# A change to a kernel

A Trainium2 kernel in Tile. Each change is traced through the code before it is run; then its result is given, and at the end why.

## The inputs

From the reference program:

~~~python
D_MODEL = 1024
BATCH = 1
SEQ = 512
DEPTH = 2
CHUNK = 128
RET_HEADS = 4
RET_QK_DIM = 128
RET_V_DIM = 256
RET_QK_WIDTH = RET_HEADS * RET_QK_DIM
RET_V_WIDTH = RET_HEADS * RET_V_DIM
GMLP_GROUPS = 4
GMLP_WIDTH = D_MODEL
GMLP_GROUP_DIM = GMLP_WIDTH // GMLP_GROUPS
POOL_WINDOWS = (2, 4, 8, 16)
POOL_GROUPS = 4
POOL_WIDTH = D_MODEL
POOL_GROUP_DIM = POOL_WIDTH // POOL_GROUPS
N_BRANCH = 3
BRANCH_WIDTH = D_MODEL
D_FF = 4 * D_MODEL
N_MOD = 6
ROPE_BASE = 10000.0
EPS = 1e-6
SPLITS = (RET_QK_WIDTH, RET_QK_WIDTH, RET_V_WIDTH, RET_V_WIDTH,
          GMLP_WIDTH, GMLP_WIDTH, POOL_WIDTH, N_BRANCH * D_MODEL)
D_IN = 2 * RET_QK_WIDTH + 2 * RET_V_WIDTH + 2 * GMLP_WIDTH + POOL_WIDTH + N_BRANCH * D_MODEL
kernel_name = "hybrid_retention_gmlp_pool_adaln"
_drawn_inputs = setup_inputs
def setup_inputs(seed: int = 0) -> dict:
    key = jax.random.key(seed)
    ks = jax.random.split(key, 20)
    f32 = jnp.float32
    nrm = lambda k, shape, s: jax.random.normal(k, shape, f32) * s
    return {
        "x": nrm(ks[0], (BATCH, SEQ, D_MODEL), 1.0),
        "c": nrm(ks[1], (BATCH, D_MODEL), 1.0),
        "positions": jnp.broadcast_to(jnp.arange(SEQ, dtype=jnp.int32), (BATCH, SEQ)),
        "w_ada": nrm(ks[2], (DEPTH, D_MODEL, N_MOD * D_MODEL), 0.5 * D_MODEL ** -0.5),
        "b_ada": nrm(ks[3], (DEPTH, N_MOD * D_MODEL), 0.01),
        "norm1": 1.0 + nrm(ks[4], (DEPTH, D_MODEL), 0.02),
        "norm2": 1.0 + nrm(ks[5], (DEPTH, D_MODEL), 0.02),
        "w_in": nrm(ks[6], (DEPTH, D_MODEL, D_IN), D_MODEL ** -0.5),
        "ws_gmlp": nrm(ks[7], (DEPTH, GMLP_GROUPS, CHUNK, CHUNK), CHUNK ** -0.5),
        "bs_gmlp": 1.0 + nrm(ks[8], (DEPTH, GMLP_GROUPS, CHUNK), 0.1),
        "vnorm_gmlp": 1.0 + nrm(ks[9], (DEPTH, GMLP_WIDTH), 0.02),
        "w_pool": nrm(ks[10], (DEPTH, POOL_GROUPS, POOL_GROUP_DIM, POOL_GROUP_DIM), POOL_GROUP_DIM ** -0.5),
        "b_pool": nrm(ks[11], (DEPTH, POOL_GROUPS, POOL_GROUP_DIM), 0.01),
        "pool_scale": 1.0 + nrm(ks[12], (DEPTH, POOL_WIDTH), 0.1),
        "w_branch": nrm(ks[13], (DEPTH, N_BRANCH, BRANCH_WIDTH, D_MODEL), BRANCH_WIDTH ** -0.5),
        "w_out": nrm(ks[14], (DEPTH, D_MODEL, D_MODEL), D_MODEL ** -0.5),
        "w_ff1": nrm(ks[15], (DEPTH, D_MODEL, D_FF), D_MODEL ** -0.5),
        "w_ff2": nrm(ks[16], (DEPTH, D_FF, D_MODEL), D_FF ** -0.5),
        "final_norm": 1.0 + nrm(ks[17], (D_MODEL,), 0.02),
    }
def setup_inputs(seed=0):
    import zlib
    import numpy as np
    out = dict(_drawn_inputs(seed))
    spreads = {}
    factors = {'norm1': 6.361,
     'norm2': 4.578,
     'bs_gmlp': 3.589,
     'vnorm_gmlp': 8.0,
     'b_pool': 43.646,
     'pool_scale': 2.786,
     'final_norm': 8.36}
    for name, (base, spread) in spreads.items():
        noise = np.random.default_rng([zlib.crc32(name.encode()), seed]).standard_normal(out[name].shape)
        drawn = base * np.exp(spread * noise) if base else spread * noise
        out[name] = __import__('jax').numpy.asarray(drawn.astype(out[name].dtype))
    for name, factor in factors.items():
        out[name] = (out[name] * factor).astype(out[name].dtype)
    return out
~~~

## The kernel

This version passes the check below. Parts that the changes do not touch are left out, as marked.

~~~python
import math
from contextlib import ExitStack
import numpy as np
import concourse.bass as bass
import concourse.bacc as bacc
import concourse.tile as tile
from concourse import mybir
from concourse.bass_utils import run_bass_kernel_spmd
F32 = mybir.dt.float32
F32R = mybir.dt.float32r
I32 = mybir.dt.int32
AF = mybir.ActivationFunctionType
ALU = mybir.AluOpType
P = 128
D = 1024
S = 512
KB = D // P
DEPTH = 2
H = 4
NCH = S // P
EPS = 1e-6
WINDOWS = (2, 4, 8, 16)
PAD = 16
DFF = 4096
OFF_Q, OFF_K, OFF_V, OFF_G = 0, 512, 1024, 2048
OFF_U, OFF_VS, OFF_P, OFF_GATE = 3072, 4096, 5120, 6144
SH1, SC1, GT1, SH2, SC2, GT2 = range(6)
V_BADA = 0
V_N1 = V_BADA + DEPTH * 48
V_N2 = V_N1 + DEPTH * KB
V_FN = V_N2 + DEPTH * KB
V_VN = V_FN + KB
V_BP = V_VN + DEPTH * KB
V_PS = V_BP + DEPTH * KB
V_END = V_PS + DEPTH * KB
C_INVF = 0
C_SIGN = 1
C_RC = 2
C_END = C_RC + 4 * PAD
LOOKAHEAD = 2
UNIT_BUFS = 4
BIG_BUFS = 31
HT = S // 2
FORMS = {"W1a": (0, 0), "W1b": (0, S), "S1": (1, 0), "S2": (1, S), "S3": (2, 0), "S4": (2, S), "W2b": (3, 0)}
ORDERED = {kb: "mid" for kb in range(2, KB - 2)} | {KB - 2: "last", KB - 1: None}
HALVES = (slice(0, S // 2), slice(S // 2, S))
def two_pi_parts(n):
    from decimal import Decimal, getcontext
    getcontext().prec = 60
    rest = Decimal("6.28318530717958647692528676655900576839433879875021164")
    parts = []
    for _ in range(n):
        e = math.floor(math.log2(abs(float(rest)))) - 11
        q = int((rest / (Decimal(2) ** e)).to_integral_value())
        part = Decimal(q) * (Decimal(2) ** e)
        parts.append(float(part))
        rest -= part
    return parts
def shape_constants():
    c = np.zeros((P, C_END), np.float64)
    half = P // 2
    inv = 10000.0 ** (-np.arange(half) / half)
    c[:, C_INVF] = np.concatenate([inv, inv])
    c[:half, C_SIGN] = 1.0
    c[half:, C_SIGN] = -1.0
    for i, w in enumerate(WINDOWS):
        c[:, C_RC + i * PAD:C_RC + (i + 1) * PAD] = 1.0 / np.minimum(np.arange(1, PAD + 1), w)
    dec = np.zeros((P, H, S), np.float64)
    j = np.arange(P)[:, None]
    t = np.arange(S)[None, :]
    for h in range(H):
        gamma = 1.0 - 2.0 ** (-5.0 - h)
        dec[:, h] = np.where(t >= j, gamma ** np.maximum(t - j, 0), 0.0) * P ** -0.5
    return c.astype(np.float32), dec.astype(np.float32)
class Split:
    def __init__(self, pool, name):
        self.pool, self.name = pool, name
        self.t = {}
    def part(self, which, kb):
        key = (which, kb // 2)
        if key not in self.t:
            self.t[key] = self.pool.tile([P, 2, S], F32R, tag="b4", name=f"{self.name}_{which}{kb // 2}")
        return self.t[key][:, kb % 2, :]
    def hi(self, kb):
        return self.part("hi", kb)
    def lo(self, kb):
        return self.part("lo", kb)
    def two(self, which, k2):
        self.part(which, 2 * k2)
        return self.t[which, k2]
class Weights:
    def __init__(self, hi, lo):
        self.t = hi, lo
    def part(self, i, o, n):
        return self.t[i][:, o:o + n]
    def hi(self, o, n=P):
        return self.part(0, o, n)
    def lo(self, o, n=P):
        return self.part(1, o, n)
class Halved:
    def __init__(self, b, act):
        self.b, self.act = b, act
        self.sums = {}
    def add(self, p, f=None):
        b = self.b
        if f is None:
            f = []
            for k2 in (p, p + KB // 4):
                f.append(b.b4("f32"))
                hi, lo = (self.act.two(w, k2).bitcast(F32) for w in ("hi", "lo"))
                b.ttn(f[-1], hi, lo, ALU.add)
        upper, lower = f
        r11, r12, r21, r22 = upper[:, :, :HT], upper[:, :, HT:], lower[:, :, :HT], lower[:, :, HT:]
        raws = [b.b4("tsum").rearrange("p a (k s) -> p a k s", k=2) for _ in range(2)]
        t1, t2, t3, t4 = (raws[i // 2][:, i % 2] for i in range(4))
        b.ttn(t1, r12, r11, ALU.subtract)
        b.ttn(t2, r22, t1, ALU.subtract)
        b.ttn(t3, r22, r12, ALU.subtract)
        b.ttn(t4, r21, t2, ALU.subtract)
        for names, raw in zip((("T1", "T2"), ("T3", "T4")), raws):
            hi, lo = (b.big.tile([P, 2, 2, HT], F32R, tag="b4", name=b.name("tpart")) for _ in range(2))
            b.act(hi, raw, AF.Copy)
            b.ttn(lo, raw, hi.bitcast(F32), ALU.subtract)
            for i, n in enumerate(names):
                self.sums[n, p] = [t[:, i] for t in (hi, lo)]
    def parts(self, name, j):
        if name[0] == "R":
            kb = j + (0 if name[1] == "1" else KB // 2)
            tok = HALVES[int(name[2]) - 1]
            return self.act.hi(kb)[:, tok], self.act.lo(kb)[:, tok]
        return tuple(t[:, j % 2, :] for t in self.sums[name, j // 2])
class Builder:
    def __init__(self, tc, ctx, ins, out, wstream, order):
# ... lines 134 to 138 left out
        self.const = ctx.enter_context(tc.tile_pool(name="const", bufs=1))
        self.big = ctx.enter_context(tc.tile_pool(name="big", bufs=BIG_BUFS))
        self.wraw = ctx.enter_context(tc.tile_pool(name="wraw", bufs=4))
        self.whl = ctx.enter_context(tc.tile_pool(name="whl", bufs=UNIT_BUFS))
        self.sums = ctx.enter_context(tc.tile_pool(name="sums", bufs=1))
        self.dram = ctx.enter_context(tc.tile_pool(name="dram", bufs=1, space=bass.MemoryType.DRAM))
        self.tmp = ctx.enter_context(tc.tile_pool(name="tmp", bufs=8))
        self.psum = ctx.enter_context(tc.tile_pool(name="psum", bufs=6, space=bass.MemoryType.PSUM))
        self.seeded = ctx.enter_context(tc.tile_pool(name="seeded", bufs=2, space=bass.MemoryType.PSUM))
        self.n_t = 0
    def in_order(self):
        e = mybir.EngineType
        return self.tc.manual_schedule(engines={e.PE, e.DVE, e.Activation})
    def name(self, s):
        self.n_t += 1
        return f"{s}_{self.n_t}"
    def tt(self, s="t", dt=F32):
        return self.tmp.tile([P, PAD + S], dt, tag="t", name=self.name(s))[:, :S]
    def padded(self, s):
        return self.tmp.tile([P, PAD + S], F32, tag="t", name=self.name(s))
    def bank(self):
        return self.psum.tile([P, S], F32, tag="ps", name=self.name("ps"))
    def ubank(self):
        return self.seeded.tile([P, S], F32, tag="us", name=self.name("us"))
    def b4(self, s):
        return self.big.tile([P, 2, S], F32, tag="b4", name=self.name(s))
    def stt(self, out, in0, sc, op0, in1, op1):
        self.nc.vector.scalar_tensor_tensor(out, in0, sc, in1, op0, op1)
    def ttn(self, out, a, b, op):
        self.nc.vector.tensor_tensor(out, a, b, op)
    def act(self, out, in_, f, **k):
        self.nc.scalar.activation(out, in_, f, **k)
    def split(self, sp, kb, src):
        self.act(sp.hi(kb), src, AF.Copy)
        self.ttn(sp.lo(kb), src, sp.hi(kb).bitcast(F32), ALU.subtract)
    def load_raw(self, key, early=False):
        i = len(self.order)
        self.order.append(key)
        if early:
            raw = self.b4("raw").rearrange("p a s -> p (a s)")
        else:
            raw = self.wraw.tile([P, D], F32, tag="raw", name=self.name("raw"))
        self.nc.sync.dma_start(out=raw, in_=self.wstream[i])
        return raw
    def unit(self):
        return tuple(self.whl.tile([P, D], F32R, tag="w" + w, name=self.name("w" + w)) for w in ("hi", "lo"))
    def split_unit(self, src):
        n = src.shape[-1]
        hi, lo = self.unit()
        self.act(hi[:, :n], src, AF.Copy)
        self.ttn(lo[:, :n], src, hi[:, :n].bitcast(F32), ALU.subtract)
        return Weights(hi, lo)
    def load_unit(self, key, early=False):
        raw = self.load_raw(key, early)
        def mod():
            _, l, m, kb = key
            acc = self.acc[l][:, m * KB + kb:m * KB + kb + 1]
            self.nc.vector.tensor_tensor_reduce(out=raw, in0=raw, in1=self.cact, scale=0.5, scalar=0.0,
                                                op0=ALU.mult, op1=ALU.add, accum_out=acc)
            self.finish_mod(l, m, kb)
        def parts(between=None):
            if between is None:
                return self.split_unit(raw)
            hi, lo = self.unit()
            self.act(hi, raw, AF.Copy)
            between()
            return Weights(hi, lo), lambda: self.ttn(lo, raw, hi.bitcast(F32), ALU.subtract)
        return mod if key[0] == "mod" else parts
    def load_pair(self, keys):
# ... lines 208 to 210 left out
        def make(group):
            if group == 0:
                return self.split_unit(r1)
            if group == 1:
                s = self.sums.tile([P, D], F32, tag="sum", name=self.name("sum"))
# ... lines 216 to 224 left out
        return make
    def vec(self, base, l, kb):
        c = base + l * KB + kb
        return self.vecs[:, c:c + 1]
    def finish_mod(self, l, m, kb):
        eng = self.nc.gpsimd if l == 0 and m in (SC1, SH1) else self.nc.vector
        acc = self.acc[l][:, m * KB + kb:m * KB + kb + 1]
        res = self.mod[l][:, m * KB + kb:m * KB + kb + 1]
        b = self.vecs[:, V_BADA + l * 48 + m * KB + kb:V_BADA + l * 48 + m * KB + kb + 1]
        if m in (SC1, SC2):
            g = self.vec(V_N1 if m == SC1 else V_N2, l, kb)
            eng.tensor_scalar(res, acc, b, g, ALU.add, ALU.mult)
            eng.tensor_tensor(res, res, g, ALU.add)
        elif m == GT1:
            eng.tensor_scalar(res, acc, b, 0.5, ALU.add, ALU.mult)
        else:
            eng.tensor_tensor(res, acc, b, ALU.add)
    def modv(self, l, m, kb):
        return self.mod[l][:, m * KB + kb:m * KB + kb + 1]
    def step(self, keys, fn, mods=0, ordered=None):
        self.steps.append((list(keys), fn, mods, ordered))
    def step_pending(self, keys, following):
        k, make = self.pending
        self.step(k + list(keys), make(following), ordered="first")
    def run(self, mod_queue):
        pieces = []
        for keys, fn, mods, _ in self.steps:
            for k in keys:
                pieces += [(k, g) for g in range(4)] if k[0] == "pair" else [(k, None)]
            pieces += [(mod_queue.pop(0), None) for _ in range(min(mods, len(mod_queue)))]
        assert not mod_queue
        pos = made = used = 0
# ... lines 257 to 305 left out
                def form(name):
                    load_until(base + ready.get(name, 2))
                    group, o = FORMS[name]
                    w = got[k, group]
                    return w.hi(o, S), w.lo(o, S)
# ... lines 311 to 319 left out
        load_until(len(pieces))
    def mm3(self, ps, whi, wlo, ahi, alo, start, stop, weights_stationary=True, loose=False):
        mm = self.nc.tensor.matmul
        pairs = ((whi, ahi), (whi, alo), (wlo, ahi)) if weights_stationary else \
            ((whi, ahi), (wlo, ahi), (whi, alo))
        for i, (w, a) in enumerate(pairs):
            l, r = (w, a) if weights_stationary else (a, w)
            mm(ps, lhsT=l, rhs=r, start=start and i == 0, stop=stop and i == 2, skip_group_check=loose)
    def a_unit(self, w, act, kbs=range(KB), c0=0, width=P, ps=None, koff=0, tok=slice(0, S)):
        ps = self.bank() if ps is None else ps
        kbs = list(kbs)
        for i, kb in enumerate(kbs):
            o = (koff + i) * width + c0
            self.mm3(ps[:, tok], w.hi(o), w.lo(o), act.hi(kb)[:, tok], act.lo(kb)[:, tok],
                     i == 0, i == len(kbs) - 1)
        return ps
# ... lines 336 to 339 left out
        def product(ps, w, m, start):
            if w in hooks:
                hooks[w]()
            hi, lo = form(w)
            for j in range(KB // 2):
                o = slice(j * P, (j + 1) * P)
                self.mm3(ps, hi[:, o], lo[:, o], *mov.parts(m, j), start and j == 0, j == KB // 2 - 1, loose=True)
# ... lines 347 to 360 left out
    def setup(self):
        nc, const, ins = self.nc, self.const, self.ins
# ... lines 363 to 365 left out
        self.vecs = const.tile([P, V_END], F32, name="vecs")
        nc.sync.dma_start(out=self.vecs, in_=ins["vecs"])
        self.cc = const.tile([P, C_END], F32, name="cc")
        self.ones_d = const.tile([P, P], F32, name="ones_d")
        nc.vector.memset(self.ones_d, 1.0 / D)
        self.one_row = const.tile([1, P], F32, name="one_row")
# ... lines 372 to 374 left out
        self.ones_h = const.tile([P, P], F32, name="ones_h")
        nc.vector.memset(self.ones_h, 1.0 / 256)
        self.cos = const.tile([P, S], F32, name="cos")
        self.sin = const.tile([P, S], F32, name="sin")
        self.acc = [const.tile([P, 48], F32, name=f"acc{l}") for l in range(DEPTH)]
        self.mod = [const.tile([P, 48], F32, name=f"mod{l}") for l in range(DEPTH)]
        self.cact = const.tile([P, D], F32, name="cact")
# ... lines 382 to 386 left out
    def load_x(self):
# ... lines 388 to 393 left out
        nc.tensor.matmul(ms, lhsT=self.ones_d, rhs=self.eps8, start=True, stop=False)
        for kb in range(KB):
            t = self.const.tile([P, S], F32, name=f"x{kb}")
            nc.sync.dma_start(out=t, in_=self.ins["xT"][kb * P:(kb + 1) * P, :])
            self.x.append(t)
            sq = self.tt("sq")
            self.act(sq, t, AF.Square)
            if kb % 2 == 0:
                first = sq
                continue
            self.ttn(sq, first, sq, ALU.add)
            nc.tensor.matmul(ms, lhsT=self.ones_d, rhs=sq, start=False, stop=kb == KB - 1)
        for _ in range(4):
            nc.tensor.matmul(warm, lhsT=self.ones_d, rhs=self.eps8, start=True, stop=True)
    def late_consts(self):
        nc, ins = self.nc, self.ins
        self.tc.keep_in_program_order(nc.sync.dma_start(out=self.cc, in_=ins["consts"]))
        self.posi = self.tmp.tile([P, PAD + S], I32, tag="t", name="posi")[:, :S]
        self.tc.keep_in_program_order(nc.sync.dma_start(out=self.posi, in_=ins["positions"].partition_broadcast(P)))
    def rotary_tables(self):
        nc = self.nc
        C = two_pi_parts(5)
        MAGIC = 1.5 * 2.0 ** 23
        v = nc.vector
        r, n1, n2, n3 = self.tt("rot"), self.tt("rot"), self.tt("rot"), self.tt("rot")
        v.tensor_copy(r, self.posi)
        v.tensor_scalar(r, r, self.cc[:, C_INVF:C_INVF + 1], None, ALU.mult)
        def rnd(n, s):
            v.tensor_scalar(n, r, 1.0 / (2 * math.pi * s), MAGIC, ALU.mult, ALU.add)
            v.tensor_scalar(n, n, MAGIC, float(s), ALU.subtract, ALU.mult)
        def sub(n, c):
            self.stt(r, n, -c, ALU.mult, r, ALU.add)
        rnd(n1, 2.0 ** 22)
        sub(n1, C[0]); sub(n1, C[1])
# ... lines 428 to 434 left out
        v.tensor_scalar(r, r, 3.1415925, -3.1415925, ALU.min, ALU.max)
        self.stt(n1, r, -1.0, ALU.mult, r, ALU.max)
        v.tensor_scalar(n1, n1, -1.0, math.pi / 2, ALU.mult, ALU.add)
        v.tensor_scalar(n2, r, self.cc[:, C_SIGN:C_SIGN + 1], None, ALU.mult)
        self.act(self.cos, n1, AF.Sin)
        self.act(self.sin, n2, AF.Sin)
    def rsqrt(self, ms, out):
        n = ms.shape[-1]
        y, q = self.tt("rs")[:, :n], self.tt("rq")[:, :n]
        self.act(y, ms, AF.Abs_reciprocal_sqrt)
        self.ttn(q, ms, y, ALU.mult)
        self.stt(q, q, -0.5, ALU.mult, y, ALU.mult)
        self.stt(out, q, 1.5, ALU.add, y, ALU.mult)
    def norm_begin(self):
        self.ntot = None
        self.rstd = self.b4("rstd")[:, 0, :]
        self.tc.keep_in_program_order(self.nc.scalar.preload_act_table(AF.Abs_reciprocal_sqrt))
    def norm_add(self, kb, tok=slice(0, S)):
        sq = self.tt("sq")[:, tok]
        self.act(sq, self.x[kb][:, tok], AF.Square)
        if kb == 0:
            self.ntot = self.b4("ntot")[:, 0, :]
            self.nsq0 = sq
        elif kb == 1:
            self.stt(self.ntot, self.nsq0, KB * EPS, ALU.add, sq, ALU.add)
        elif kb < KB - 1:
            self.ttn(self.ntot[:, tok], self.ntot[:, tok], sq, ALU.add)
        else:
            return sq
    def norm_block(self, h, l, sc, sh, kbs, tok=slice(0, S), between=None, keep=None):
        ts = [self.tt("nt")[:, tok] for _ in kbs]
        for kb, t in zip(kbs, ts):
            self.norm_high(h, l, sc, sh, kb, tok, t)
            if keep is not None:
                self.act(keep(kb)[:, tok], t, AF.Identity, bias=self.modv(l, sh, kb))
        for i, (kb, t) in enumerate(zip(kbs, ts)):
            if between is not None and i == len(ts) - 1:
                between()
            self.norm_low(h, l, sh, kb, tok, t)
    def norm_high(self, h, l, sc, sh, kb, tok, t):
        self.stt(t, self.x[kb][:, tok], self.modv(l, sc, kb), ALU.mult, self.rstd[:, tok], ALU.mult)
        self.act(h.hi(kb)[:, tok], t, AF.Identity, bias=self.modv(l, sh, kb))
    def norm_low(self, h, l, sh, kb, tok, t):
        self.stt(h.lo(kb)[:, tok], t, self.modv(l, sh, kb), ALU.add, h.hi(kb)[:, tok].bitcast(F32), ALU.subtract)
    def layer(self, l):
        nc = self.nc
        h = Split(self.big, f"h{l}")
        yret = Split(self.big, f"yret{l}")
        ysgu = Split(self.big, f"ysgu{l}")
        ypool = Split(self.big, f"ypool{l}")
        pooled = Split(self.big, f"pool{l}")
        mrg = Split(self.big, f"mrg{l}")
        st = {}
        merged = {}
        def win(col):
            return ("A", "w_in", l, None, 0, col)
        def v_mm1(w, kb, t, n):
            self.mm3(st["vps"][2 * t + n], w.hi(n * S, S), w.lo(n * S, S),
                     h.hi(kb)[:, t * P:(t + 1) * P], h.lo(kb)[:, t * P:(t + 1) * P],
                     kb == 0, kb == KB - 1, weights_stationary=False)
        def v_mm(w, kb, ts):
            for t in ts:
                for n in range(2):
                    v_mm1(w, kb, t, n)
        def v_last():
            st["v"] = self.dram.tile([NCH, P, D], F32, tag="v", name=self.name("v"))
            for t in range(NCH):
                vt = self.b4("v")
                for n in range(2):
                    self.act(vt[:, n, :], st["vps"][2 * t + n], AF.Copy)
                nc.sync.dma_start(out=st["v"][t], in_=vt.rearrange("p a s -> p (a s)"))
        def v_startup(kb):
            def f(w, mod1=None, mod2=None, wnext=None, tail=None):
                if kb == 0:
                    st["vps"] = [self.ubank() if i < 2 else self.bank() for i in range(2 * NCH)]
                    h0, h1 = HALVES
                    ms, rs = self.ms0, self.rstd
                    t = self.tt("nt")[:, h0]
                    def ready():
                        self.rsqrt(ms[:, h0], rs[:, h0])
                        self.norm_high(h, l, SC1, SH1, 0, h0, t)
                    w, low = w(ready)
                    low()
                    self.norm_low(h, l, SH1, 0, h0, t)
                    self.rsqrt(ms[:, h1], rs[:, h1])
                    self.norm_block(h, l, SC1, SH1, (0,), h1, mod1)
                    banks = [(t, n) for t in range(NCH) for n in range(2)]
                    for half in (banks[:4], banks[4:]):
                        for i in range(3):
                            for t, n in half:
                                a = (h.hi if i < 2 else h.lo)(0)[:, t * P:(t + 1) * P]
                                nc.tensor.matmul(st["vps"][2 * t + n], lhsT=a,
                                                 rhs=w.part(1 if i == 1 else 0, n * S, S),
                                                 start=i == 0, stop=False)
                    mod2()
                    return wnext(lambda: None)
                else:
                    t = self.tt("nt")
                    self.norm_high(h, l, SC1, SH1, kb, slice(0, S), t)
                    w, low = w
                    low()
                    if mod1 is not None:
                        mod1()
                    self.norm_low(h, l, SH1, kb, slice(0, S), t)
                got = None
                if mod2 is not None:
                    mod2()
                    got = wnext(lambda: None)
                if tail is not None:
                    tail()
                v_mm(w, kb, range(NCH))
                if kb == KB - 1:
                    v_last()
                return got
            return f
        def v_following(i, units, between=None):
            if i == 0:
                st["vps"] = [None] * (2 * NCH)
            elif i == 2:
                return self.norm_block(h, l, SC1, SH1, (2,))
            self.norm_block(h, l, SC1, SH1, (0, 1), HALVES[i], between)
            def group(kb, t, n):
                def f():
                    if kb == 0:
                        st["vps"][2 * t + n] = self.ubank() if t == 0 else self.bank()
                    v_mm1(units[kb], kb, t, n)
                return f
            return [group(kb, t, n) for kb in range(2) for t in (2 * i, 2 * i + 1) for n in range(2)]
        def v_step(kb):
            def f(w):
                if kb < KB - 1:
                    self.norm_block(h, l, SC1, SH1, (kb + 1,))
                v_mm(w, kb, range(NCH))
                if kb == KB - 1:
                    v_last()
            return f
        def vkey(kb):
            return ("K", "w_in", l, None, kb, OFF_V)
# ... lines 573 to 576 left out
            self.step_pending([vkey(0), vkey(1)], v_following)
            for kb in range(2, KB):
                self.step([vkey(kb)], v_step(kb), ordered=ORDERED[kb])
        def vs_step(n, k2):
            def f(w):
                if k2 == 0:
                    st["gps"] = [self.bank() for _ in range(NCH)]
                    if n == 0:
                        st["vg"] = [self.b4("vg") for _ in range(NCH)]
                        if l == 0:
                            self.late_consts()
                            self.rotary_tables()
                        pin = self.tc.keep_in_program_order
                        mix = self.b4("mix")
                        self.wsT, self.bbc = (mix[:, i, :].rearrange("p (h s) -> p h s", h=H) for i in range(2))
                        pin(nc.sync.dma_start(out=self.wsT, in_=self.ins["wsT"][l]))
                        pin(nc.sync.dma_start(out=self.bbc, in_=self.ins["bs"][l:l + 1].partition_broadcast(P)))
                        nc.gpsimd.affine_select(self.wsT, self.wsT, pattern=[[0, H], [1, P]], base=0,
                                                channel_multiplier=-1, compare_op=ALU.is_ge, fill=0.0)
                if n == 1 and k2 in (0, 2):
                    hx.add(k2 // 2)
                for t in range(NCH):
                    for i in range(2):
                        kb = 2 * k2 + i
                        self.mm3(st["gps"][t], w.hi(i * S, S), w.lo(i * S, S),
                                 h.hi(kb)[:, t * P:(t + 1) * P], h.lo(kb)[:, t * P:(t + 1) * P],
                                 kb == 0, kb == KB - 1, weights_stationary=False)
                if k2 == 3:
                    for t in range(NCH):
                        self.act(st["vg"][t][:, n, :], st["gps"][t], AF.Gelu_apprx_tanh)
                    if n == 1:
                        self.vs_stats(l, st)
            return f
        for n in range(2):
            for k2 in range(4):
                self.step([("K2", "w_in", l, None, k2, OFF_VS + n * S)], vs_step(n, k2), mods=0)
        def qk_step(hd, what):
            def f(w):
                if what == "q":
                    if hd % 2 == 0:
                        self.dec = self.b4("dec")
                        nc.sync.dma_start(out=self.dec, in_=self.ins["decay"][:, hd:hd + 2, :])
                    vh = self.b4("vh").rearrange("p a (b e) -> p (a b) e", b=2)
                    nc.sync.dma_start(out=vh, in_=st["v"][:, :, hd * 256:(hd + 1) * 256].rearrange("t p e -> p t e"))
                    st["v", hd] = vh
                ps = self.a_unit(w, h)
                r, m = self.tt("qk" + what), self.tt("m")
                self.ttn(r, ps, self.cos, ALU.mult)
                self.ttn(m[:64], ps[64:], self.sin[64:], ALU.mult)
                self.ttn(m[64:], ps[:64], self.sin[:64], ALU.mult)
                self.ttn(r, r, m, ALU.add)
                st[what] = r
            return f
        def g_step(hd, e):
            def f(w):
                ps = self.a_unit(w, h)
                if e == 0:
                    st["sg", hd] = self.b4("sg")
                t = self.tt("tg")
                self.act(t, ps, AF.Tanh, scale=0.5)
                self.stt(st["sg", hd][:, e, :], t, 1.0, ALU.add, ps, ALU.mult)
            return f
        def scores(hd):
            q, k = st.pop("q"), st.pop("k")
            sc = []
            for j in range(NCH):
                ps = self.bank()
                w = S - j * P
                nc.tensor.matmul(ps[:, :w], lhsT=k[:, j * P:(j + 1) * P], rhs=q[:, j * P:], start=True, stop=True)
                if j == 0:
                    t = self.b4("sc")
                    a = t[:, 0, :]
                elif j == 1:
                    a = t[:, 1, :w]
                elif j == 2:
                    t = self.b4("sc")
                    a = t[:, 0, :w]
                else:
# ... lines 655 to 658 left out
        def attend(hd):
            sc = st.pop(("sc", hd))
            ops = []
            sq = []
            for e in range(2):
                ps = self.bank()
                for j in range(NCH):
                    nc.tensor.matmul(ps[:, j * P:], lhsT=st["v", hd][:, j, e * P:(e + 1) * P], rhs=sc[j],
                                     start=j == 0, stop=j == NCH - 1)
                s = self.tt("osq")
                self.act(s, ps, AF.Square)
                ops.append(ps)
                sq.append(s)
            self.stt(sq[0], sq[0], 2 * EPS, ALU.add, sq[1], ALU.add)
            st["o", hd] = ops, sq[0]
        def attend_norm(hd):
            ops, sq = st.pop(("o", hd))
            sg = st.pop(("sg", hd))
            ms = self.bank()
            nc.tensor.matmul(ms, lhsT=self.ones_h, rhs=sq, start=True, stop=True)
            rs = self.tt("rs")
            self.rsqrt(ms, rs)
            for e in range(2):
                kb = 2 * hd + e
                t = self.tt("yr")
                self.stt(t, ops[e], 0.5, ALU.mult, rs, ALU.mult)
                self.ttn(t, t, sg[:, e, :], ALU.mult)
                self.split(yret, kb, t)
        def retention():
            for hd in range(H):
                self.step([win(OFF_Q + hd * P)], qk_step(hd, "q"))
                def kf(w, hd=hd):
                    if hd > 0:
                        attend(hd - 1)
                    qk_step(hd, "k")(w)
                self.step([win(OFF_K + hd * P)], kf)
                def g0(w, hd=hd):
                    if hd > 0:
                        attend_norm(hd - 1)
                    g_step(hd, 0)(w)
                self.step([win(OFF_G + hd * 256)], g0)
                def gf(w, hd=hd):
                    g_step(hd, 1)(w)
                    scores(hd)
                self.step([win(OFF_G + hd * 256 + P)], gf)
        hx = Halved(self, h)
        parked = self.dram.tile([2, KB // 2, P, D], F32, tag="merged", name=self.name("parked"))
        def recall(n, k2):
            merged[k2] = self.b4("merged")
            nc.sync.dma_start(out=merged[k2].rearrange("p a s -> p (a s)"), in_=parked[n, k2])
        def gate_step(n, k2):
            def f(form):
                hooks = {}
                if n == 0 and k2 == 1:
                    attend(H - 1)
                    hooks["W1b"] = lambda: attend_norm(H - 1)
                g = self.b4("gate")
                def tanh(out, in_):
                    self.act(out, in_, AF.Tanh, scale=0.5)
                self.pair(form, hx, g, tanh, hooks)
                tanh(g[:, :, HT:], g[:, :, HT:])
                for i in range(2):
                    st["gate", 2 * k2 + i] = g[:, i, :]
                if (n, k2) in ((0, 1), (2, 0)):
                    recall(0 if n == 2 else 1, 0)
            return f
        def branch_step(n, y, c):
            def f(w):
                k2, i = c // 2, c % 2
                if n == 1 and i == 0:
                    merged[k2] = self.b4("merged")
                if n != 1 and i == 0 and k2 + 1 < KB // 2:
                    recall(0 if n == 2 else 1, k2 + 1)
                ps = self.a_unit(w, y)
                t = st.pop(("gate", c))
                m = merged[k2][:, i, :]
                if n == 1:
                    self.stt(m, t, 1.0, ALU.add, ps, ALU.mult)
                else:
                    self.stt(t, t, 1.0, ALU.add, ps, ALU.mult)
                    self.ttn(m, m, t, ALU.add)
                if n == 2:
                    self.split(mrg, c, m)
                elif i == 1:
                    nc.sync.dma_start(out=parked[n, k2], in_=merged[k2].rearrange("p a s -> p (a s)"))
            return f
        def gates(n, k2, mods=0):
            c = OFF_GATE + n * D + 2 * k2 * P
            self.step([("pair", win(c), win(c + P))], gate_step(n, k2), mods=mods)
        def branch(n, y, mods=0):
            ahead = 2 if n == 0 else 1
            for k2 in range(ahead):
                gates(n, k2, mods)
            for k2 in range(KB // 2):
                for c in (2 * k2, 2 * k2 + 1):
                    self.step([("A", "w_branch", l, n, 0, c * P)], branch_step(n, y, c), mods=mods)
                if k2 + ahead < KB // 2:
                    gates(n, k2 + ahead, mods)
        def u_step(c):
            def f(w):
                ps = self.a_unit(w, h)
                gu = self.tt("gu")
                self.act(gu, ps, AF.Gelu_apprx_tanh)
                g = c // 2
                mx = self.bank()
                for t in range(NCH):
                    nc.tensor.matmul(mx[:, t * P:(t + 1) * P],
                                     lhsT=st["vg"][t][:, c // 4, (c % 4) * P:(c % 4) * P + P],
                                     rhs=st["wsr"][t // 2][:, t % 2, g * P:(g + 1) * P], start=True, stop=True)
                y = self.tt("ysg")
                bb = self.bbc[:, g, :].unsqueeze(1).to_broadcast([P, NCH, P])
                self.stt(y.rearrange("p (a s) -> p a s", a=NCH), mx.rearrange("p (a s) -> p a s", a=NCH),
                         self.vec(V_VN, l, c), ALU.mult, bb, ALU.add)
                self.ttn(y, y, gu, ALU.mult)
                self.split(ysgu, c, y)
            return f
        for c in range(KB):
            self.step([win(OFF_U + c * P)], u_step(c), mods=1)
        branch(1, ysgu, mods=1)
        retention()
        branch(0, yret, mods=1 if l == 0 else 0)
        def p_step(c):
            def f(w):
                ps = self.a_unit(w, h)
                g = c // 2
                wd = WINDOWS[g]
                pt, w0, w1 = (self.padded("pool") for _ in range(3))
                pwork = (w0, w1)
                nc.gpsimd.memset(pt[:, :PAD], 0.0)
                self.act(pt[:, PAD:], ps, AF.Copy)
                src, n, i = pt, 1, 0
                while n < wd:
                    dst = pwork[i % 2]
                    self.ttn(dst[:, n:], src[:, n:], src[:, :PAD + S - n], ALU.add)
                    if n * 2 < wd:
                        nc.vector.memset(dst[:, :n], 0.0)
                    src, n, i = dst, n * 2, i + 1
                o = pwork[i % 2][:, PAD:]
                self.stt(o, src[:, PAD:], 1.0 / wd, ALU.mult, pt[:, PAD:], ALU.subtract)
                rc = self.cc[:, C_RC + g * PAD:C_RC + (g + 1) * PAD]
                f16 = self.tt("f16")[:, :PAD]
                self.ttn(f16, src[:, PAD:2 * PAD], rc, ALU.mult)
                self.ttn(o[:, :PAD], f16, pt[:, PAD:2 * PAD], ALU.subtract)
                self.split(pooled, c, o)
            return f
        def wpool_step(c0):
            def f(w):
                for gg in range(2):
                    g = c0 // 2 + gg
                    for e in range(2):
                        c = 2 * g + e
                        ps = self.a_unit(w, pooled, kbs=(2 * g, 2 * g + 1), c0=e * P, width=256, koff=2 * gg)
                        t = self.tt("yp")
                        nc.vector.tensor_scalar(t, ps, self.vec(V_BP, l, c), self.vec(V_PS, l, c), ALU.add, ALU.mult)
                        self.split(ypool, c, t)
            return f
        for c in range(KB):
# ... lines 816 to 825 left out
        def residual(g, c, ps, tok=slice(0, S)):
            self.stt(self.x[c][:, tok], ps[:, tok], self.modv(l, g, c), ALU.mult, self.x[c][:, tok], ALU.add)
        def res_step(act, g, c, last):
            def f(w):
                if last and c == 0:
                    self.norm_begin()
                ps = self.a_unit(w, act)
                residual(g, c, ps)
                if last:
                    self.norm_add(c)
            return f
        def res_last(act, g, following):
            def f(w6, w7, *units):
                h0, h1 = HALVES
                a, b = KB - 2, KB - 1
                ms = [None, None]
                def unit(w, tok, kbs=range(KB), ps=None):
                    ps = self.bank() if ps is None else ps
                    for kb in kbs:
                        o = kb * P
                        self.mm3(ps[:, tok], w.hi(o), w.lo(o), act.hi(kb)[:, tok],
                                 act.lo(kb)[:, tok], kb == 0, kb == KB - 1)
                    return ps
                def stat(i, rhs, start):
                    if start:
                        ms[i] = self.bank()
                    tok = HALVES[i]
                    nc.tensor.matmul(ms[i][:, tok], lhsT=self.ones_d, rhs=rhs, start=start, stop=not start)
                p6 = unit(w6, h0)
                residual(g, a, p6, h0)
                self.norm_add(a, h0)
                p7 = unit(w7, h0)
                residual(g, b, p7, h0)
                sq = self.norm_add(b, h0)
                p6 = unit(w6, h1, range(0, 6))
                stat(0, self.ntot[:, h0], True)
                stat(0, sq, False)
                self.rsqrt(ms[0][:, h0], self.rstd[:, h0])
                unit(w6, h1, range(6, KB), p6)
                p7 = unit(w7, h1)
                def last_blocks():
                    nonlocal sq
                    residual(g, a, p6, h1)
                    sq6 = self.tt("sq")[:, h1]
                    self.act(sq6, self.x[a][:, h1], AF.Square)
                    residual(g, b, p7, h1)
                    sq = self.norm_add(b, h1)
                    self.ttn(self.ntot[:, h1], self.ntot[:, h1], sq6, ALU.add)
                groups = following(0, units, last_blocks)
                cut = 5 * len(groups) // 16 + (2 if units == () else 1)
                for emit in groups[:cut]:
                    emit()
                stat(1, self.ntot[:, h1], True)
                stat(1, sq, False)
                self.rsqrt(ms[1][:, h1], self.rstd[:, h1])
                for emit in groups[cut:]:
                    emit()
                for emit in following(1, units):
                    emit()
                if following.__name__ != "final":
                    following(2, units)
            return f
        def res_steps(keys, act, g, last):
            n = KB - 2 if last else KB
            for c in range(n):
                self.step([keys[c]], res_step(act, g, c, last), mods=0 if last else 1)
            if last:
                self.pending = (keys[n:], lambda following: res_last(act, g, following))
        res_steps([("A", "w_out", l, None, 0, c * P) for c in range(KB)], mrg, GT1, True)
        h2 = Split(self.big, f"hh{l}")
        h2x = Halved(self, h2)
        hid = [Split(self.big, f"hid{l}_{q}") for q in range(4)]
        whole = {}
        def keep(kb):
            if kb // 2 not in whole:
                whole[kb // 2] = self.b4("h32")
            return whole[kb // 2][:, kb % 2, :]
        def norm2(kbs, *a):
            self.norm_block(h2, l, SC2, SH2, kbs, *a, keep=keep)
        def act2(q, c, ps):
            r, s = self.tt("r"), self.tt("s")
            self.act(r, ps, AF.Relu)
            self.act(s, r, AF.Square)
            self.split(hid[q], c, s)
        def ff1_mm(w, kb, c, tok=slice(0, S)):
            self.mm3(st["fps"][c][:, tok], w.hi(c * P), w.lo(c * P),
                     h2.hi(kb)[:, tok], h2.lo(kb)[:, tok], kb == 0 and tok.start == 0, kb == KB - 1)
        def ff1_following(i, units, between=None):
            if i == 0:
                st["fps"] = [None] * KB
            elif i == 2:
                return norm2((2,))
            norm2((0, 1), HALVES[i], between)
            def group(kb, c):
                def f():
                    if kb == 0 and i == 0:
                        st["fps"][c] = self.ubank() if c < 2 else self.bank()
                    ff1_mm(units[kb], kb, c, HALVES[i])
                return f
            order = [(kb, c) for kb in range(2) for c in range(KB - 1)] + [(0, KB - 1), (1, KB - 1)]
            return [group(kb, c) for kb, c in order]
        def ff1_kb(kb):
            def f(w):
                if kb < KB - 1:
                    norm2((kb + 1,))
                for p in range(2):
                    if kb == 5 + p:
                        h2x.add(p, (whole.pop(p), whole.pop(p + 2)))
                for c in range(KB):
                    ff1_mm(w, kb, c)
                if kb == KB - 1:
                    for c in range(KB):
                        act2(0, c, st["fps"][c])
            return f
        def ff1_step(q, c):
            def f(w):
                act2(q, c, self.a_unit(w, h2))
            return f
        def wff1(q, c):
            return ("A", "w_ff1", l, None, 0, q * D + c * P)
        def ff1_pair(q, k2):
            def f(form):
                y = self.b4("pair")
                relu = lambda out, in_: self.act(out, in_, AF.Relu)
                self.pair(form, h2x, y, relu)
                relu(y[:, :, HT:], y[:, :, HT:])
                self.act(y, y, AF.Square)
                hi, lo = (hid[q].two(w, k2) for w in ("hi", "lo"))
                self.act(hi, y, AF.Copy)
                self.ttn(lo, y, hi.bitcast(F32), ALU.subtract)
            return f
        def ff1(q, k2s):
            for k2 in k2s:
                if q == 1 and k2 < 2:
                    for c in (2 * k2, 2 * k2 + 1):
                        self.step([wff1(q, c)], ff1_step(q, c))
                else:
                    self.step([("pair", wff1(q, 2 * k2), wff1(q, 2 * k2 + 1))], ff1_pair(q, k2))
        def ff2(q):
            res_steps([("A", "w_ff2", l, None, q * D, c * P) for c in range(KB)], hid[q], GT2, q == 3)
        def fkey(kb):
            return ("K", "w_ff1", l, None, kb, 0)
        self.step_pending([fkey(0), fkey(1)], ff1_following)
        for kb in range(2, KB):
            self.step([fkey(kb)], ff1_kb(kb), ordered=ORDERED[kb])
        ff1(1, (0, 1))
        ff2(0)
        ff1(1, (2, 3))
        ff1(2, (0,))
        ff2(1)
        ff1(2, (1, 2, 3))
        ff1(3, (0,))
        ff2(2)
        ff1(3, (1, 2, 3))
        ff2(3)
    def vs_stats(self, l, st):
        nc = self.nc
        ss = self.const.tile([P, 4 * NCH], F32, name=self.name("vss"))
        ms, y, q = ss[:, NCH:2 * NCH], ss[:, 2 * NCH:3 * NCH], ss[:, 3 * NCH:]
        junk = self.b4("junk").rearrange("p a s -> p (a s)")
        for t in range(NCH):
            a = st["vg"][t].rearrange("p a s -> p (a s)")
            nc.vector.tensor_tensor_reduce(out=junk, in0=a, in1=a, scale=1.0, scalar=0.0, op0=ALU.mult, op1=ALU.add,
                                           accum_out=ss[:, t:t + 1])
        nc.vector.tensor_scalar(ms, ss[:, :NCH], 1.0 / D, EPS, ALU.mult, ALU.add)
        self.act(y, ms, AF.Abs_reciprocal_sqrt)
        self.ttn(q, ms, y, ALU.mult)
        self.stt(q, q, -0.5, ALU.mult, y, ALU.mult)
        self.stt(y, q, 1.5, ALU.add, y, ALU.mult)
        st["wsr"] = [self.b4("wsr") for _ in range(2)]
        for t in range(NCH):
            nc.vector.tensor_scalar(st["wsr"][t // 2][:, t % 2, :], self.wsT.rearrange("p h s -> p (h s)"),
                                    y[:, t:t + 1], None, ALU.mult)
    def final(self, i, units, between=None):
        nc = self.nc
        tok = HALVES[i]
        def pair(k2):
            def f():
                t = self.b4("fo")[:, :, tok]
                for j in range(2):
                    kb = 2 * k2 + j
                    self.stt(t[:, j, :], self.x[kb][:, tok], self.vecs[:, V_FN + kb:V_FN + kb + 1], ALU.mult,
                             self.rstd[:, tok], ALU.mult)
                o = self.out[k2 * 2 * P:(k2 + 1) * 2 * P, tok].rearrange("(a p) s -> p a s", p=P)
                nc.sync.dma_start(out=o, in_=t)
            return f
        pair(0)()
        if between is not None:
            between()
        return [pair(k2) for k2 in range(1, KB // 2)]
    def build(self):
        self.startup = ExitStack()
        self.startup.enter_context(self.in_order())
        self.setup()
# ... lines 1020 to 1026 left out
        for m in mods[:2]:
            self.load_unit(m, early=True)()
        for kb in range(1, KB):
            k, f, *rest_ = self.steps[kb]
            self.steps[kb] = ([mods[2 * kb], mods[2 * kb + 1]] + k, f, *rest_)
        self.run(rest)
def n_units():
    per = 9216 // P + 3 * KB + 2 + KB + 2 * (DFF // P) + 48
    return DEPTH * per
# ... lines 1036 to 1054 left out
def cols(v):
    return np.ascontiguousarray(v).reshape(-1, P).T
SHAPES = {
# ... lines 1058 to 1061 left out
def build_program():
    nc = bacc.Bacc("TRN2", target_bir_lowering=False, num_devices=1, dynamic_dma_scratch_size=1024)
    ins = {k: nc.dram_tensor(f"in_{k}", s, dt, kind="ExternalInput").ap() for k, (s, dt) in SHAPES.items()}
    wstream = nc.dram_tensor("in_weights", (n_units(), P, D), F32, kind="ExternalInput").ap()
    out = nc.dram_tensor("out_0_dram", (D, S), F32, kind="ExternalOutput").ap()
    order = []
    with tile.TileContext(nc, schedule_with_timeline_sim=True) as tc:
        with ExitStack() as ctx:
            Builder(tc, ctx, ins, out, wstream, order).build()
    assert len(order) == n_units()
    return nc, order
# ... lines 1073 to 1086 left out
def kernel(**inputs):
    a = {k: np.asarray(v) for k, v in inputs.items()}
    nc, order = build_program()
    r = run_bass_kernel_spmd(nc, [pack(a, order)], core_ids=[0])
    return np.ascontiguousarray(r.results[0]["out_0_dram"].T)[None]
~~~

## The check

Each version is built for the chip and then run in the instruction-level simulator with its race detector on. The run must end, and the outputs must be finite and agree with the reference within bounds. A version can fail by a data race, a semaphore race, a deadlock, NaN or inf, wrong values, a read of memory that it has not written, or a refusal by the build. The simulator fills memory that was never written with NaN and refuses most reads of bytes that still belong to an earlier tile. Tile gives a tile its slot at its first write; tiles of one tag take their slots in the order in which the code first writes them, while other ready work may be reordered; a deadlock over slots is found when the kernel is built. The race detector takes semaphore waits and drains, with what follows from them, as order. Queue order serves between TensorE's matmuls and transposes, except in the row-tile case below; on another engine it does not order a compute instruction's write after an earlier compute instruction's read, whatever the distance. It also counts as data races, when nothing orders them, two engines on one PSUM bank and 32-partition quadrant, reads included; two matmuls from different row tiles of one tiling mode into one bank and quadrant; and two Pool instructions in which different Q7 cores both read or both write the same 16 partitions, the cores being counted from each operand's start partition. A wait on an engine's compute instruction covers its earlier compute instructions. Most reads of SBUF or PSUM bytes last written under another tensor's name are refused, padding included.

## Change 1, to the kernel above

~~~diff
--- before.py
+++ after.py
@@ -39,6 +39,7 @@
 C_END = C_RC + 4 * PAD
 LOOKAHEAD = 2
 UNIT_BUFS = 4
+MIX_BEHIND = 3
 BIG_BUFS = 31
 HT = S // 2
 FORMS = {"W1a": (0, 0), "W1b": (0, S), "S1": (1, 0), "S2": (1, S), "S3": (2, 0), "S4": (2, S), "W2b": (3, 0)}
@@ -604,8 +605,7 @@
                 if k2 == 3:
                     for t in range(NCH):
                         self.act(st["vg"][t][:, n, :], st["gps"][t], AF.Gelu_apprx_tanh)
-                    if n == 1:
-                        self.vs_stats(l, st)
+                    self.vs_stats(n, st)
             return f
         for n in range(2):
             for k2 in range(4):
@@ -757,21 +757,27 @@
         def u_step(c):
             def f(w):
                 ps = self.a_unit(w, h)
-                gu = self.tt("gu")
+                st["gu", c] = gu = self.tt("gu")
                 self.act(gu, ps, AF.Gelu_apprx_tanh)
-                g = c // 2
-                mx = self.bank()
-                for t in range(NCH):
-                    nc.tensor.matmul(mx[:, t * P:(t + 1) * P],
-                                     lhsT=st["vg"][t][:, c // 4, (c % 4) * P:(c % 4) * P + P],
-                                     rhs=st["wsr"][t // 2][:, t % 2, g * P:(g + 1) * P], start=True, stop=True)
-                y = self.tt("ysg")
-                bb = self.bbc[:, g, :].unsqueeze(1).to_broadcast([P, NCH, P])
-                self.stt(y.rearrange("p (a s) -> p a s", a=NCH), mx.rearrange("p (a s) -> p a s", a=NCH),
-                         self.vec(V_VN, l, c), ALU.mult, bb, ALU.add)
-                self.ttn(y, y, gu, ALU.mult)
-                self.split(ysgu, c, y)
-            return f
+                for e in range(KB) if c == KB - 1 else ():
+                    if e >= c - MIX_BEHIND:
+                        mix_step(e)
+                if c < KB - 1 and c >= MIX_BEHIND:
+                    mix_step(c - MIX_BEHIND)
+            return f
+        def mix_step(c):
+            g = c // 2
+            mx = self.bank()
+            for t in range(NCH):
+                nc.tensor.matmul(mx[:, t * P:(t + 1) * P],
+                                 lhsT=st["vg"][t][:, c // 4, (c % 4) * P:(c % 4) * P + P],
+                                 rhs=st["wsr"][t // 2][:, t % 2, g * P:(g + 1) * P], start=True, stop=True)
+            y = self.tt("ysg")
+            bb = self.bbc[:, g, :].unsqueeze(1).to_broadcast([P, NCH, P])
+            self.stt(y.rearrange("p (a s) -> p a s", a=NCH), mx.rearrange("p (a s) -> p a s", a=NCH),
+                     self.vec(V_VN, l, c), ALU.mult, bb, ALU.add)
+            self.ttn(y, y, st.pop(("gu", c)), ALU.mult)
+            self.split(ysgu, c, y)
         for c in range(KB):
             self.step([win(OFF_U + c * P)], u_step(c), mods=1)
         branch(1, ysgu, mods=1)
@@ -919,7 +925,7 @@
             def group(kb, c):
                 def f():
                     if kb == 0 and i == 0:
-                        st["fps"][c] = self.ubank() if c < 2 else self.bank()
+                        st["fps"][c] = self.ubank() if c >= KB - 2 else self.bank()
                     ff1_mm(units[kb], kb, c, HALVES[i])
                 return f
             order = [(kb, c) for kb in range(2) for c in range(KB - 1)] + [(0, KB - 1), (1, KB - 1)]
@@ -978,15 +984,21 @@
         ff2(2)
         ff1(3, (1, 2, 3))
         ff2(3)
-    def vs_stats(self, l, st):
+    def vs_stats(self, n, st):
         nc = self.nc
-        ss = self.const.tile([P, 4 * NCH], F32, name=self.name("vss"))
-        ms, y, q = ss[:, NCH:2 * NCH], ss[:, 2 * NCH:3 * NCH], ss[:, 3 * NCH:]
-        junk = self.b4("junk").rearrange("p a s -> p (a s)")
+        if n == 0:
+            st["vss"] = self.const.tile([P, 5 * NCH], F32, name=self.name("vss"))
+        ss = st["vss"]
+        ms, y, q, s0 = (ss[:, i * NCH:(i + 1) * NCH] for i in range(1, 5))
+        junk = self.b4("junk")[:, 0, :]
         for t in range(NCH):
-            a = st["vg"][t].rearrange("p a s -> p (a s)")
+            a = st["vg"][t][:, n, :]
+            acc = (s0 if n == 0 else ss)[:, t:t + 1]
             nc.vector.tensor_tensor_reduce(out=junk, in0=a, in1=a, scale=1.0, scalar=0.0, op0=ALU.mult, op1=ALU.add,
-                                           accum_out=ss[:, t:t + 1])
+                                           accum_out=acc)
+        if n == 0:
+            return
+        self.ttn(ss[:, :NCH], ss[:, :NCH], s0, ALU.add)
         nc.vector.tensor_scalar(ms, ss[:, :NCH], 1.0 / D, EPS, ALU.mult, ALU.add)
         self.act(y, ms, AF.Abs_reciprocal_sqrt)
         self.ttn(q, ms, y, ALU.mult)
~~~

### Trace

1. The hunks in order.
 - `MIX_BEHIND = 3` is a new constant.
 - `vs_step` calls `self.vs_stats(n, st)` for both n, where before it ran for n = 1 only.
 - `u_step` keeps `gu` (pool `tmp`, tag "t", 8 slots) in `st["gu", c]`. The mixing matmuls, "ysg" and the `ysgu` split move to `mix_step`, which runs later.
 - In `ff1_following`, the accumulators on `ubank()` (pool `seeded`, 2 banks) change from c = 0, 1 to c = 6, 7. The other six use `bank()` (pool `psum`, 6 banks).
 - `vs_stats` works per half. The `vss` tile is [P, 20] where it was [P, 16], `junk` is [P, 512], the n = 0 sums go to `s0`, and one add joins the halves.

2. `vs_stats`, who writes what. `ss` has columns 0..3 for the sums, `ms` is 4..7, `y` 8..11, `q` 12..15 and `s0` 16..19. At n = 0 the loop t = 0..3 writes `s0[:, t]`, then returns. At n = 1 it writes `ss[:, t]`, and then `self.ttn(ss[:, :NCH], ss[:, :NCH], s0, ALU.add)` reads two written ranges. `st["vss"]` is created at n = 0, and `st` is made anew in each `layer`. Each squared half `st["vg"][t][:, n, :]` has just been written by the Gelu activation with the same n. The sum of two halves divided by D equals the old mean square. All operands are in SBUF, fp32, [P, 512], [P, 4] or [P, 1]. Both `ttn` inputs start at partition 0, in the same quadrant. Values hold.

3. Does the extra `junk` crowd tag "b4"? It is only written, so it frees after the four reductions. At the n = 1 call about 8 (h) + 4 (vg) + 1 (mix) + 8 (hx sums) + 1 (junk) + 2 (wsr) = 24 of 31 are held. At the n = 0 call the hx sums do not exist yet, so fewer are held. That closes.

4. SBUF bytes per partition, as far as printed. big 31×4096 = 126976, wraw 16384, whl 2×4×4096 = 32768, sums 4096, tmp 8×2112 = 16896: together 197120. The printed const tiles: vecs 736, cc 264, three of 512 = 1536, cos and sin 4096, acc and mod 768, cact 4096, x 16384, making 27880. The two vss tiles are 160 (were 128). The sum is 225160. A further 2048 for `eps8`, if it lives in const, gives 227208. Against 224 KiB = 229376 less the 1024 of scratch requested, 228352 remains. Growth is 32 bytes raw, 64 if rounded to 32. Some lines are left out, so the total cannot be completed; nothing printed shows an overflow.

5. `mix_step` trips. c = 0, 1, 2: only `gu`. c = 3: `mix_step(0)`. c = 6: `mix_step(3)`. c = 7: the `for e` loop runs e ≥ 4, so 4, 5, 6, 7. Each of 0..7 runs once, and each `st.pop(("gu", c))` finds its entry. `mix_step` is bound in `layer` before any step executes.

6. Can tag "t" lock? At c = 3, gu0..gu3 and one ysg are held: five. At c = 7, gu4..gu7 are held and ysg4 takes a fifth slot. gu4 is freed by `self.ttn(y, y, st.pop(("gu", c)), ALU.mult)`, whose inputs do not wait on any later slot. Eight slots suffice.

7. Banks in `u_step(7)`: ps frees after its Gelu, and mx4..mx7 each free after their own `stt`. The last reads of `vg`, `wsr` and `bbc` still sit in step 7, before `branch(1, ysgu, mods=1)`, so their lifetimes are unchanged. `ysgu` is complete by then. No lock there.

8. Now `ff1_following`. `order` is (0,0)..(0,6), (1,0)..(1,6), (0,7), (1,7): 16 groups for i = 0. In `res_last`, `cut = 5 * len(groups) // 16 + (2 if units == () else 1)`, and `units` holds two weight units, so cut = 5 + 1 = 6. The groups emitted before `stat(1, self.ntot[:, h1], True)` are (0,0) to (0,5).

9. Pool `psum` by hand before the change: c = 0, 1 on `seeded`, c = 2..5 on four banks, then `ms[1] = self.bank()` takes a fifth. c = 6 takes the sixth. c = 7 is emitted last, after `ms[1]` has been released by its `rsqrt`. It fits exactly.

10. After the change: c = 0..5 all call `self.bank()`, each with a first write in its group. All six slots are taken. The earlier users have gone or can go: p6 and p7 of h0 after their residuals, `ms[0]` after its `rsqrt`, and p6 and p7 of h1 after the residuals in `last_blocks`, run as `between` ahead of the groups. Then `ms[1]` asks for a seventh bank of tag "ps". The two `seeded` banks stand free, but that is another pool.

11. Could one of the six be freed first? fps[0..5] still receive the kb = 1 matmuls, the `following(1, units)` matmuls on h1, and kb = 2..7 in `ff1_kb`. Their last reader is `act2(0, c, st["fps"][c])` at kb = 7. The h1 matmuls need `norm2((0, 1), HALVES[1], ...)`, which reads `self.rstd[:, h1]`. That is written by `self.rsqrt(ms[1][:, h1], self.rstd[:, h1])`, which needs the matmul into `ms[1]`. So `ms[1]` waits for a slot of fps[0..5], and their release waits for `ms[1]`.

12. Could reordering rescue it? Tiles of one tag are first written in code order, so `ms[1]` cannot take a bank before fps[5]. The cycle holds on every schedule, and already in layer 0, since `self.step_pending([fkey(0), fkey(1)], ff1_following)` runs in each layer. The left-out parts of `run` do not alter the bank requests printed here.

13. Does `v_following` share this? It keeps `self.ubank() if t == 0`; with 8 groups, cut = 2 + 1 = 3, taking two seeded banks and one psum bank before `ms[1]`. No problem there.

14. Weighing: the statistics and the delayed mixing hold on the printed lines. The moved `ubank` choice gives a certain slot cycle, one bank short at `stat(1, ...)`. It is expected to be found while the kernel is built, before any data race or value could matter.

Verdict before the run: it deadlocks (chance of passing: 3 in 100).

### Result

The version deadlocked.

~~~text
DeadlockException: Deadlock detected!
Tile raw_885_5607 (needed by I-5608, InstDMACopy from kernel.py::182) is waiting for a slot of tag 'raw' of pool 'wraw' (bufs=4); all of that tag's slots are held by raw_869_5493, raw_872_5499, raw_876_5534, raw_881_5572.
Tile ps_860_5386 (needed by I-5387, InstMatmult from kernel.py::859) is waiting for a slot of tag 'ps' of pool 'psum' (bufs=6); all of that tag's slots are held by ps_854_5362, ps_855_5366, ps_856_5370, ps_857_5374, ps_858_5378, ps_859_5382.
If the tiles on a line above must be live at the same time, raise bufs= for their tag or give some of them another tag.
  line 1101, in kernel: nc, order = build_program()
  line 1080, in build_program: with tile.TileContext(nc, schedule_with_timeline_sim=True) as tc:
~~~

## Trying a fix

Steps 10 and 11 found it: ps_854 to ps_859 are `fps` 0 to 5 on `self.bank()`, and ps_860, needed at line 859, is `ms[1]`. The repair must keep two of the accumulators before the cut on `ubank()`; c = 0, 1 restores the counted layout.

~~~diff
--- before.py
+++ after.py
@@ -926,5 +926,5 @@
                 def f():
                     if kb == 0 and i == 0:
-                        st["fps"][c] = self.ubank() if c >= KB - 2 else self.bank()
+                        st["fps"][c] = self.ubank() if c < 2 else self.bank()
                     ff1_mm(units[kb], kb, c, HALVES[i])
                 return f
~~~

Before `ms[1]`, four accumulators hold `psum` banks and the statistic takes a fifth, so its `rsqrt` can run; c = 6 takes the sixth, and c = 7 reuses the released one. The wait on tag "raw" should go with the cycle. What may still be hidden is a lock in the delayed mixing, at most about five of eight "t" slots by count, or a const total grown by up to 64 bytes. Both look small. Chance of passing: 93 in 100.

The patched version passed the check.

The patched version passes, so the slot cycle is gone and nothing behind it fails the check; it was not run on a chip. The patch cures the fault and gives up only the move of the `ubank()` accumulators. "must keep two" is too strong: by count one before the cut is enough, since five accumulators leave `ms[1]` the sixth bank. The printed code shows another place: by the same count, a `cut` of 5 for these sixteen groups would leave `ms[1]` the sixth `psum` bank, and c = 5 would take it after the `rsqrt`. That was not run.

## Why change 1 failed

The deciding rule is that, when all of a tag's slots are held, a new tile of the tag waits for the last access, read or write, of a slot's holder, and that first writes of one tag keep code order. It comes from the stated Tile order, `bufs=6` and the message. Idle banks of `seeded` cannot serve a request to `psum`. Before the change, the two earliest accumulators sat in `seeded`, so the statistic always found a bank before its own `rsqrt` was needed.

On a chip. The build stops while the instructions are being ordered, so no program exists and nothing reaches a chip.

The trace in hindsight. The forecast of a deadlock was right, and steps 8 to 11 decided it. Step 12 relied on the left-out parts of `run` not altering the bank requests; the message fits that. Its claim that layer 0 is already hit follows from the code, which makes the same bank requests in each layer; the message itself names no layer. Step 4's SBUF total stayed partial; the patched version, with the same `vss` and `junk` tiles, settles that the space suffices. It also shows that the delayed `mix_step` and the halved statistics pass the check. The trace did not foresee the `raw` wait.

To carry over. When accumulators move between PSUM pools, count per pool the banks held at each later request in emission order, above all where a cut in the group list places a statistic's bank among accumulators whose release depends on that statistic.
